# A change to a kernel

A Trainium2 kernel in raw Bass. Each change is traced through the code before it is run; then its result is given, and at the end why.

## The inputs

From the reference program:

~~~python
D_MODEL = 1024
BATCH = 1
SEQ = 256
DEPTH = 2
DEC_BATCH = 8
DEC_SEQ = 4
PAST_LEN = 2048
PAGE_SIZE = 128
N_MIXERS = 2
N_CONV_LAYERS = (DEPTH + N_MIXERS - 1) // N_MIXERS
N_RET_LAYERS = DEPTH // N_MIXERS
CONV_DIM = D_MODEL
CONV_WIDTH = 3
RET_HEADS = 4
RET_DK = D_MODEL // RET_HEADS
RET_DV = 2 * RET_DK
RET_CHUNK = 128
ROPE_BASE = 10000.0
N_MEM = 256
XA_HEADS = 4
XA_DIM = D_MODEL // XA_HEADS
XA_WIDTH = XA_HEADS * XA_DIM
N_GROUPS = 4
EXPERTS_PER_GROUP = 8
N_EXPERTS = N_GROUPS * EXPERTS_PER_GROUP
TOP_K_IN_GROUP = 2
EXPERT_FF = 256
EPS = 1e-6
CONV_MIX_W = 3 * CONV_DIM
CONV_IN = CONV_MIX_W + XA_WIDTH
CONV_OUT_IN = CONV_DIM + XA_WIDTH
RET_MIX_W = 2 * RET_HEADS * RET_DK + 2 * RET_HEADS * RET_DV
RET_IN = RET_MIX_W + XA_WIDTH
RET_OUT_IN = RET_HEADS * RET_DV + XA_WIDTH
kernel_name = 'hybrid_conv_retention_hmoe_step'
_drawn_inputs = setup_inputs
def setup_inputs(seed: int = 0) -> dict:
    key = jax.random.key(seed)
    ks = jax.random.split(key, 24)
    f32 = jnp.float32
    def nrm(k, shape, scale):
        return jax.random.normal(k, shape, f32) * scale
    return {
        'x_prompt': nrm(ks[0], (BATCH, SEQ, D_MODEL), 1.0),
        'x_sample': nrm(ks[1], (DEC_BATCH, DEC_SEQ, D_MODEL), 1.0),
        'state_conv': nrm(ks[2], (N_CONV_LAYERS, DEC_BATCH, CONV_WIDTH - 1, CONV_DIM), 1.0),
        'state_ret': nrm(ks[3], (N_RET_LAYERS, DEC_BATCH, RET_HEADS, RET_DK, RET_DV), 0.25),
        'cache_mem_k': nrm(ks[4], (DEPTH, DEC_BATCH, N_MEM, XA_HEADS, XA_DIM), 1.0),
        'cache_mem_v': nrm(ks[5], (DEPTH, DEC_BATCH, N_MEM, XA_HEADS, XA_DIM), 1.0),
        'mem_prompt': nrm(ks[6], (BATCH, N_MEM, D_MODEL), 1.0),
        'norm_mix': 1.0 + nrm(ks[7], (DEPTH, D_MODEL), 0.02),
        'norm_ffn': 1.0 + nrm(ks[8], (DEPTH, D_MODEL), 0.02),
        'mem_norm': 1.0 + nrm(ks[9], (DEPTH, D_MODEL), 0.02),
        'w_mem_kv': nrm(ks[10], (DEPTH, D_MODEL, 2 * XA_WIDTH), D_MODEL ** -0.5),
        'conv_w_in': nrm(ks[11], (N_CONV_LAYERS, D_MODEL, CONV_IN), D_MODEL ** -0.5),
        'conv_w': nrm(ks[12], (N_CONV_LAYERS, CONV_WIDTH, CONV_DIM), CONV_WIDTH ** -0.5),
        'conv_w_out': nrm(ks[13], (N_CONV_LAYERS, CONV_OUT_IN, D_MODEL), CONV_OUT_IN ** -0.5),
        'ret_w_in': nrm(ks[14], (N_RET_LAYERS, D_MODEL, RET_IN), D_MODEL ** -0.5),
        'ret_gn': 1.0 + nrm(ks[15], (N_RET_LAYERS, RET_HEADS * RET_DV), 0.02),
        'ret_w_out': nrm(ks[16], (N_RET_LAYERS, RET_OUT_IN, D_MODEL), RET_OUT_IN ** -0.5),
        'moe_w_group': nrm(ks[17], (DEPTH, D_MODEL, N_GROUPS), D_MODEL ** -0.5),
        'moe_w_router': nrm(ks[18], (DEPTH, D_MODEL, N_EXPERTS), D_MODEL ** -0.5),
        'moe_w_gate_up': nrm(ks[19], (DEPTH, N_EXPERTS, D_MODEL, 2 * EXPERT_FF), D_MODEL ** -0.5),
        'moe_w_down': nrm(ks[20], (DEPTH, N_EXPERTS, EXPERT_FF, D_MODEL), EXPERT_FF ** -0.5),
        'final_norm': 1.0 + nrm(ks[21], (D_MODEL,), 0.02),
    }
def setup_inputs(seed=0):
    import zlib
    import numpy as np
    out = dict(_drawn_inputs(seed))
    spreads = {}
    factors = {'mem_norm': 2.768, 'ret_gn': 3.099, 'final_norm': 2.752}
    for name, (base, spread) in spreads.items():
        noise = np.random.default_rng([zlib.crc32(name.encode()), seed]).standard_normal(out[name].shape)
        drawn = base * np.exp(spread * noise) if base else spread * noise
        out[name] = __import__('jax').numpy.asarray(drawn.astype(out[name].dtype))
    for name, factor in factors.items():
        out[name] = (out[name] * factor).astype(out[name].dtype)
    return out
~~~

## The kernel

This version passes the check below. Parts that the changes do not touch are left out, as marked.

~~~python
from contextlib import ExitStack
import numpy as np
import concourse.bass as bass
from concourse import mybir
F32 = mybir.dt.float32
I32 = mybir.dt.int32
U32 = mybir.dt.uint32
ALU = mybir.AluOpType
ACT = mybir.ActivationFunctionType
AX = mybir.AxisListType
P = 128
D = 1024
# ... lines 13 to 15 left out
T = TP + TD
# ... lines 17 to 21 left out
NE, NG = 32, 4
EPG = NE // NG
EPS = 1e-6
SLOT = 4096
R = 7
SPILL = 6
FILL = 1
CAP = 32
PASSES = -(-T // CAP)
PK = 4
PACKS = NE // PK
SPILL_PE = {"picked": 1, "turned": 2, "gate_up": 3, "gates_turned": 4, "act_turned": 5, "rows": 6}
SPILL_DVE = {"began": 1, "selected": 2, "gated": 3, "x_out": 7, "xt_out": 9, "gates_out": 10, "silu": 11, "act": 12,
             "actT_out": 13, "rows_out": 15, "added": 23}
STEP_PE, STEP_DVE = 14, 22
FIRST = ((0, 2), (2, 4), (4, 8))
PIECE = (0, 0, 1, 1, 2, 2, 2, 2)
BIG = 3.0e38
BLK = [(0, 128), (128, 128), (256, 32)]
# ... lines 41 to 47 stand in the diff
        out += [("gu", (l, i, c)) for c in range(4)]
        if l == 0 and i in MEMORY_IN:
            out.append(("kv1", MEMORY_IN[i]))
        out += [("dn", (l, i, n)) for n in range(2)]
    return out
HOLD = 3
RIN_BLOCKS = (2, 3, 5, 6, 8, 9, 11, 12)
SEQ_B = ([("rin", 0)]
         + [x for h in range(H) for x in [("rin", 3 * h + c) for c in (1, 2, 3)] + [("st", 2 * h + f) for f in range(2)]]
         + [("rin", 13)]
         + [("kc1", c) for c in range(4)] + [("vc1", c) for c in range(4)] + [("rout", c) for c in range(6)])
SEQ = SEQ_A + pack_sequence(0) + SEQ_B + pack_sequence(1)
EXTRA = {("gu", (0, 1, 1)): 0, ("gu", (0, 1, 2)): 4, ("gu", (1, 1, 1)): 1, ("gu", (1, 1, 2)): 2, ("gu", (1, 1, 3)): 3,
         ("gu", (0, 0, 3)): 5, ("gu", (1, 0, 3)): 6,
         ("dn", (1, 2, 1)): 8, ("gu", (1, 3, 0)): 9, ("dn", (0, 2, 1)): 10,
         ("dn", (0, 2, 0)): 11}
PARTS_AHEAD_OF = {("dn", (0, 0, 0)): ((("gu", (0, 1, 2)), 0), (("gu", (0, 0, 3)), 0)),
                  ("gu", (0, 1, 0)): ((("gu", (0, 1, 1)), 0), (("gu", (0, 1, 1)), 1)),
                  ("gu", (0, 1, 3)): ((("gu", (0, 0, 3)), 1), (("gu", (0, 1, 2)), 1)),
                  ("kv1", 0): ((("gu", (0, 0, 3)), 2), (("gu", (0, 1, 1)), 2)),
                  ("gu", (0, 3, 0)): ((("dn", (0, 2, 1)), 0), (("dn", (0, 2, 1)), 1),
                                      (("dn", (0, 2, 0)), 0), (("dn", (0, 2, 0)), 1)),
                  ("gu", (1, 0, 0)): ((("gu", (1, 1, 1)), 0), (("gu", (1, 1, 1)), 1), (("gu", (1, 0, 3)), 0),
                                      (("gu", (1, 1, 3)), 0), (("gu", (1, 1, 3)), 1)),
                  ("dn", (1, 1, 0)): ((("gu", (1, 1, 2)), 0), (("gu", (1, 0, 3)), 1)),
                  ("dn", (1, 1, 1)): ((("gu", (1, 0, 3)), 2), (("gu", (1, 0, 3)), 3), (("gu", (1, 0, 3)), 4)),
                  ("gu", (1, 3, 1)): ((("dn", (1, 2, 1)), 0), (("gu", (1, 3, 0)), 0))}
BY_HALVES = {("gu", (0, 1, 3)): 0, ("dn", (1, 1, 0)): 1}
HELD_BEFORE = {("dn", (1, 2, 1)): ("gu", (1, 1, 1)), ("gu", (1, 3, 0)): ("gu", (1, 1, 2)),
               ("dn", (0, 2, 1)): ("gu", (0, 1, 1)), ("dn", (0, 2, 0)): ("gu", (0, 1, 2))}
SPLIT = ("gu", (1, 2, 0))
RING = [name for name in SEQ if name not in EXTRA]
for held in range(HOLD + 1):
    RING.insert(RING.index(("rin", 0)) + 1 + R * held, ("held", held))
AT = {name: n for n, name in enumerate(RING)}
LOADS = {name: sum(1 for m in range(n % R, n + 1, R) if RING[m][0] != "held") for n, name in enumerate(RING)}
SPILL_AT = {("dn", (l, PACKS - 1, 1)): l for l in range(2)}
def constant_columns():
    cols = [("ident", P), ("ones", P), ("tri", P), ("cos", T), ("sin", T),
            ("decay", H * 2 * P), ("dmask", TD), ("inner", H * NS), ("tail", 2 * H), ("kvm", 2 * H), ("fold", P),
            ("neghalf", 3), ("thr", PASSES - 1), ("slots", CAP)]
    at, out = 0, {}
# ... lines 90 to 103 left out
def build(nc, a):
    with ExitStack() as ctx:
# ... lines 106 to 108 left out
        def S(name):
            if name not in sems:
                sems[name] = ctx.enter_context(nc.semaphore(name))
            return sems[name]
# ... lines 113 to 115 left out
        xT_ = sb("xT", KD * T)
# ... lines 117 to 119 left out
        bank = [ctx.enter_context(nc.psum_tensor(f"bank{i}", [P, 512], F32)) for i in range(8)]
        def C(name, rows=P):
            o, w = CC[name]
            return cst[0:rows, o:o + w]
# ... lines 124 to 126 left out
        def ar(off, n):
            return arena[:, off:off + n]
        def v3(ap, k):
            return ap.rearrange("p (k t) -> p k t", k=k)
        def v4(ap, o, k):
            return ap.rearrange("p (o k n) -> p o k n", o=o, k=k)
        HM1, KTO, VO, SQO, CATO, PHO, QMO = 0, 2048, 4096, 6144, 8448, 15360, 18688
        xT, hT = v3(xT_[:, :], KD), v3(hT_[:, :], KD)
# ... lines 135 to 142 left out
        qx = v3(ar(PHO, 8 * T), 8)
# ... lines 144 to 151 left out
        kept = v3(ar(PHO + 2752, T), 2)
        u_sb = v3(ar(PHO + 2752 + T, T), 2)
# ... lines 154 to 157 left out
        zr = v3(ar(PHO, 4 * T), 4)
        kept_r, u_r, rot2 = v3(ar(PHO + 4 * T, T), 2), v3(ar(PHO + 5 * T, T), 2), ar(PHO + 6 * T, T)
        full = [ar(SQO + 576 + 306 * i, 306) for i in range(2)]
        yc = [ar(SQO + 1188 + 288 * i, T) for i in range(2)]
        stc = v3(ar(PHO + 2304, 128), 8)
        cvp = v3(ar(PHO + 2432, 16), 8)
        cvs = v3(ar(PHO + 2448, 128), 8)
# ... lines 165 to 168 left out
        qTh, kTh = v3(ar(PHO, 576), 2), v3(ar(PHO + 576, 576), 2)
        vtok = v3(ar(PHO + 2304, 1024), 2)
        s1, on = v3(ar(HM1, 1024), 2), v3(ar(HM1 + 1024, 1024), 2)
        ktail, ST = v3(ar(SQO, 512), 2), ar(SQO + 512, 384)
        rot = ar(SQO + 896, 288)
        dec = CATO + 16 * T
        early = v3(ar(CATO + 2048, KD * T), KD)
        cosr, sinr = ar(SQO + 1184, T), ar(SQO + 1472, T)
        vdec, odec, ocr = ar(dec, 512), ar(dec + 512, 512), ar(dec + 1024, 512)
        kvar = [ar(dec + 1536 + 256 * i, 256) for i in range(2)]
        STd = ar(dec + 2048, TD)
        th = [ar(SQO + 1184 + 288 * i, T) for i in range(2)]
        bn6, mv, gv = small[:, 36:48], small[:, 48:52], small[:, 52:56]
        idle = small[0:1, 62:63]
        nrm = ar(PHO + 2752, 576)
        ms, rstd = nrm[:, 0:288], nrm[:, 288:576]
        ro = [PHO]
        def rt(n, dt=F32):
            x = ar(ro[0], n)
            ro[0] += n
# ... lines 189 to 202 stand in the diff
        cmx, cgt, npf = rt(1), rt(PASSES - 1), rt(1)
        rk = v3(rt(3 * NE), 3)
        router = rt(576)
        wr_sb, lpart = router[:, 0:288], router[:, 288:576]
        ms3, rstd3 = rt(3), rt(3)
        npass = small[:, 60:62].bitcast(I32)
        ROUTE = 1728
        assert ro[0] <= PHO + ROUTE and PHO + ROUTE + 3072 <= 20992
        XGO = CATO + 2048 + SLOT
        htok_ = v3(ar(PHO + ROUTE, 2048), 2)
        htok = [htok_[:, b, :] for b in range(2)]
        htok3 = ar(PHO + ROUTE + 2048, 256)
        yo_, xg_ = [ar(CATO + o, 1024) for o in (2048, 4096)], [ar(CATO + o, 1024) for o in (3072, 5120)]
        onehot = ar(SQO, 3 * P).rearrange("p (b c s) -> p b c s", b=3, c=PK)
        gated = ar(SQO + 384, 3 * P).rearrange("p (b c s) -> p b c s", b=3, c=PK)
        onehot_m, gated_m = v3(ar(SQO, 3 * P), 3), v3(ar(SQO + 384, 3 * P), 3)
        act_, tg = ar(SQO + 768, FF), ar(SQO + 1024, FF)
        actT = v3(ar(SQO + 1280, FF), 2)
# ... lines 221 to 229 left out
        def beside(name):
            half, waves = SLOT // 2, CC["cos"][0]
            return {0: (ar(CATO, half), ar(CATO + 4608, 1536), ar(CATO + 4096, 512)),
# ... lines 233 to 236 left out
                    5: (ar(PHO + ROUTE + 2304, 1536), ar(KTO + 1024, 1024), ar(SQO + 768, 1536)),
# ... lines 238 to 243 left out
        def first_half():
            waves = CC["cos"][0]
            return ar(PHO + ROUTE + 2304, 1536), cst[:, waves + 1088:waves + 1600]
# ... lines 247 to 272 left out
        def wait_used(eng, name):
            k, c = name
            if k in ("gu", "dn"):
                l, i, part = c
                eng.wait_ge(S("gu_sum" if k == "gu" else "y_sum"), (4 if k == "gu" else 2) * (PACKS * l + i) + part + 1)
                return
            sem, v = {"kv0": ("kv_sum", 2 * (c + 1)), "kv1": ("kv_sum", 8 + 2 * (c + 1)),
# ... lines 280 to 312 left out
            return OUT_FIRST[i] + OUT_ORDER[i][(what, c)]
        def tile_done(i, o):
            if o >= 4:
                return out_mixed(i, "tile", o)
            return out_mixed(i, "x21" if o < 2 else "x12", OUT_CHUNKS[i] - 2)
        def projected(i, c, p):
            return (0, 7 * 3 + 4, 7 * 3 + 4 + 7 * 5 + 4)[i] + 7 * c + p
        OUT_PRODUCT = {"p7": 1, "p1": 2, "p2": 3, "p6": 4, "p5": 5, "p4": 6, "p3": 7}
        def out_summed(i, what, c):
            return (0, 3 * 3 + 5 * len(RIN_BLOCKS))[i] + 3 * c + {"s3": 1, "s1": 2, "s4": 3}[what]
        def out_kept(i, c):
            return (CIN_KEPT, CIN_KEPT + 3 + 3 * len(RIN_BLOCKS))[i] + c + 1
        def out_quarter(i, c, q):
            return v4(slot(AT[(("cout", "rout")[i], c)] % R)[:, q * quarter:(q + 1) * quarter], 2, 4)
        def out_turned(i, b):
            at = ((CATO + 16 * T, KTO), (SQO, PHO + ROUTE, CATO))[i][b]
            return [v3(ar(at + 2 * T * n, 2 * T), 4) for n in range(4)]
        def out_banks():
            return [v3(bank[b][:, 0:T], 2) for b in (3, 2, 1, 4)]
# ... lines 332 to 338 stand in the diff
            return RIN_FIRST + 4 + 5 * RIN_BLOCKS.index(c) + ("c11", "u3", "c22", "c21", "c12").index(what) + 1
        def rin_kept(what, c):
            return CIN_KEPT + 3 + 3 * RIN_BLOCKS.index(c) + ("p1", "u2", "p5").index(what) + 1
        def rin_summed(what, c):
            return 3 * 3 + 5 * RIN_BLOCKS.index(c) + {"s3": 1, "s2": 3, "s1": 4, "s4": 5}[what]
        def rin_quarter(c, q):
            w = slot(AT[("rin", c)] % R)[:, q * quarter:(q + 1) * quarter]
            return [v3(w[:, 512 * o:512 * o + 512], 4) for o in range(2)]
        def rin_whole(c, q):
            return slot(AT[("rin", c)] % R)[:, q * quarter:(q + 1) * quarter]
        def quad_banks(h):
            return bank[4:8] if h == H - 1 else bank[0:4]
        def block_banks(c):
            return [v3(bank[b][:, 0:T], 2) for b in ((0, 1, 7, 4) if c % 3 == 2 else (0, 1, 2, 3))]
        def cin_quarter(c, q):
            return v4(slot(AT[("cin", c)] % R)[:, q * quarter:(q + 1) * quarter], 2, 4)
        def cin_banks(c):
            return [v3(bank[4 * (c % 2) + n][:, 0:T], 2) for n in range(4)]
        @block.sync
        def _(sp):
# ... lines 359 to 365 left out
            def source(name):
                k, c = name
                if k in ("kv0", "kv1"):
# ... lines 369 to 371 left out
                if k in ("gu", "dn"):
                    l, i, part = c
                    return a[k][((4 if k == "gu" else 2) * (PACKS * l + i)) + part]
                return a[k][c]
            def spill(L):
                sp.wait_ge(S(f"npass{L}"), 1)
                more = sp.value_load(npass[0:1, L:L + 1], min_val=0, max_val=PASSES - 1)
                with sp.If(more > 0):
                    sp.wait_ge(S("y_added"), KD * PACKS * (L + 1))
                    with sp.Fori(0, more) as p:
                        with sp.Fori(0, PACKS) as i:
                            sp.wait_ge(S(f"spill_dve{L}"), p * (STEP_DVE * PACKS) + i * STEP_DVE + SPILL_DVE["began"])
                            for j in range(SPILL):
                                src = a["gu"][bass.ds(i * 4 + (L * 4 * PACKS + j), 1)] if j < 4 else \
                                    a["dn"][bass.ds(i * 2 + (L * 2 * PACKS + j - 4), 1)]
# ... lines 387 to 435 left out
            for name in RING:
                for other, part in PARTS_AHEAD_OF.get(name, ()):
                    load_part(other, part)
                if name == ("gu", (1, 0, 0)):
# ... lines 440 to 470 left out
        def _(pe):
# ... lines 472 to 509 left out
            def attention(i):
# ... lines 511 to 531 left out
                def turn(q):
# ... lines 533 to 537 left out
                    for mb in range(2):
                        mm = pe.transpose(bank[3 + q % 2][:, mb * P:(mb + 1) * P], Pm[q % 2][:, mb * P:(mb + 1) * P],
                                          C("ident"))
# ... lines 541 to 592 left out
                for dt in range(2):
                    mm = pe.transpose(bank[0][:, dt * P:(dt + 1) * P], od[:, dt * P:(dt + 1) * P], C("ident"))
# ... lines 595 to 648 left out
            def partial_logits(i, k):
# ... lines 650 to 653 left out
                pe.matmul(bank[6][0:NG + NE, 0:T], wr[:, k, :], xT[:, k, :], start=(k == 0), stop=(k == KD - 2),
                          skip_group_check=True).then_inc(S("partial"), 1)
            def turn_scaled(i, k):
                if k >= 2:
                    pe.wait_ge(S("htok_out"), KD * i + k - 1)
                for b in range(2):
                    mm = pe.transpose(bank[5 + 2 * (k % 2)][:, b * P:(b + 1) * P], xT[:, k, b * P:(b + 1) * P],
                                      C("ident"))
# ... lines 662 to 665 left out
            def decode_rows(half):
                for g in range(4):
                    mm = pe.matmul(bank[5 + 2 * half][32 * g:32 * g + 32, 2 * P:3 * P], xT[:, 2 * g + half, TP:T],
                                   C("ident"), start=True, stop=True, skip_group_check=True)
                mm.then_inc(S("h_turned"), 1)
            def token_sums(k):
                for b in range(2):
                    pe.matmul(token_bank[:, b:b + 1], sq[:, k, b * P:(b + 1) * P], C("ones")[:, 0:1],
                              start=(k == 0 and b == 0), stop=(k == KD - 1), skip_group_check=True)
                for g in range(4):
                    mm = pe.matmul(token_bank[32 * g:32 * g + 32, 2:3], sq[:, k, TP:T], C("ones")[:, 0:1],
                                   start=False, stop=(k == KD - 1), skip_group_check=True)
                return mm
            def partial_sums(i):
                E = NG + NE
                pe.wait_ge(S("squares_added"), 2 * i + 3)
                pe.wait_ge(S("mixing"), tile_done(i, 4 + TOKEN_TILE))
                token_sums(0)
                pe.wait_ge(S("partial_out"), i + 1)
# ... lines 685 to 700 stand in the diff
                    pe.matmul(bank[3][:, :], C("ident"), xT_[:, 0:512], start=True, stop=True)
                pe.wait_ge(S("htok_out"), KD * (i + 1))
                pe.wait_ge(S("chosen"), 2 * i + 1)
                ranks = v3(bank[5][:, 0:4 * NE], 4)
                pe.matmul(ranks[:, 0:2, :], C("tri"), M[:, 0:2, :], start=True, stop=False, skip_group_check=True)
                pe.matmul(ranks[:, 1:3, :], C("ones"), M[:, 0:1, :].to_broadcast([P, 2, NE]), start=False,
                          stop=False, skip_group_check=True)
                pe.matmul(ranks[:, 2, :], C("ones"), M[:, 1, :], start=False, stop=False, skip_group_check=True)
                for g in range(4):
                    pe.matmul(ranks[32 * g:32 * g + 32, 2, :], C("tri", TD)[:, 0:TD], M[0:TD, 2, :], start=False,
# ... lines 711 to 717 stand in the diff
                                   stop=(bb == 2), skip_group_check=True)
                mm.then_inc(S("counted"), 1)
            def picked_decode():
                for m in range(4):
                    r = slice(32 * m, 32 * m + 32)
                    pe.matmul(bank[X_BANKS[m]][:, 0:256], onehot_m[r, 2, :], htok3[r, :], start=True, stop=False,
                              skip_group_check=True)
            def picked_prompt(m):
                for b in range(2):
                    mm = pe.matmul(bank[X_BANKS[m]][:, 0:256], onehot_m[:, b, :], htok[b][:, m * 256:(m + 1) * 256],
                                   start=False, stop=(b == 1), skip_group_check=True)
                return mm
            def gate_up_landed(L, i, c):
                name = ("gu", (L, i, c))
                if name in EXTRA:
                    pe.wait_ge(*beside_in(name))
                    return blocks(beside(name))
                if name in BY_HALVES:
# ... lines 736 to 740 left out
            def down_landed(L, i, n):
                name = ("dn", (L, i, n))
# ... lines 743 to 773 left out
            def turn_gates():
                for b, (t0, n) in enumerate(BLK):
                    mm = pe.transpose(bank[7][:, t0:t0 + n], gated_m[0:n, b, :], C("ident", n)[:, 0:n])
                return mm
            def turn_act():
                for f in range(2):
                    mm = pe.transpose(bank[3][:, f * P:(f + 1) * P], act_[:, f * P:(f + 1) * P], C("ident"))
                return mm
            def turn_picked(n, src):
                for k in range(4):
                    mm = pe.transpose(bank[n][:, k * P:(k + 1) * P], src[:, (4 * n + k) * P:(4 * n + k + 1) * P],
                                      C("ident"))
                return mm
            def spread(L, o, b):
                return pe.matmul(bank[b][:, 0:T], yo_[L][:, o * P:(o + 1) * P], GT, start=True, stop=True)
            def experts(L):
                def pick(i):
                    pe.wait_ge(S("selected"), PACKS * L + i + 1)
                    if i >= 2:
                        pe.wait_ge(S("y_out_a"), PACKS * L + i - 1)
                        pe.wait_ge(S("y_out_d"), PACKS * L + i - 1)
# ... lines 795 to 805 stand in the diff
                        if o == 0:
                            pe.wait_ge(S("y_out_a"), PACKS * L + i + 1)
                        if o == 0 and i:
                            pe.wait_ge(S("y_added"), KD * PACKS * L + KD * i)
                        if o == 4:
                            pe.wait_ge(S("y_out_d"), PACKS * L + i + 1)
                        if o == 6 and L == 1 and i == PACKS - 1:
                            pe.wait_ge(S("y_out_a"), 2 * PACKS + 1)
                        if o == 1 and i != PACKS - 2:
                            pe.wait_ge(S("actT_out"), PACKS * L + min(i + 2, PACKS))
                        if o >= 3:
                            pe.wait_ge(S("y_added"), KD * PACKS * L + KD * i + o - 2)
                        spread(L, o, SPREAD[i == PACKS - 2][o % 3]).then_inc(S("spread"), 1)
                def last_quarters():
                    i = PACKS - 1
                    pe.wait_ge(S("last_half"), 16)
                    down_quarter(0, slot(AT[RING[-1]] % R)).then_inc(S("y_sum"), 1)
                    down_quarter(1, landed(pe, RING[-1])).then_inc(S("y_sum"), 1)
                    combine(i, (4, 5))
                    pe.wait_ge(S("squares_added"), 6)
                    final_sums((0,), "squared", KD * NORM["final"])
# ... lines 827 to 834 stand in the diff
                        more = pe.value_load(npass[0:1, L:L + 1], min_val=0, max_val=PASSES - 1)
                    if i >= 2:
                        pe.wait_ge(S("y_added"), KD * PACKS * L + KD * (i - 1))
                    for c in range(4):
                        if c < 2:
                            pe.wait_ge(S("xt_out_a"), 4 * (PACKS * L + i) + 2 * c + 2)
                        if c == 2:
                            pe.wait_ge(S("xt_out_d"), PACKS * L + i + 1)
                        if c == 2 and i == PACKS - 1:
                            combine(i - 1, range(0, 5))
# ... lines 845 to 850 stand in the diff
                        pick(i + 1)
                    if i == 0:
                        pe.wait_ge(S(f"npass{L}"), 1)
                    if L == 0 and i in MEMORY_IN:
                        j = 2 * MEMORY_IN[i]
                        if j:
                            pe.wait_ge(S("kv1_out"), j)
                        memory_kv(1, j)
                        memory_kv(1, j + 1)
                    pe.wait_ge(S("gated"), PACKS * L + i + 1)
                    if i:
                        pe.wait_ge(S("gt_out"), PACKS * L + i)
                    turn_gates().then_inc(S("gt_turned"), 1)
                    if L == 0 and i in MEMORY_IN:
                        pe.wait_ge(S("kv1_out"), 2 * MEMORY_IN[i] + 2)
                    pe.wait_ge(S("act_ready"), PACKS * L + i + 1)
                    turn_act().then_inc(S("act_turned"), 1)
                    if i and i < PACKS - 1:
                        combine(i - 1)
                    if i + 1 < PACKS:
                        turn_x(i + 1)
# ... lines 872 to 879 left out
                with pe.If(more > 0):
                    pe.wait_ge(S("y_added"), KD * PACKS * L + KD * PACKS)
                    with pe.Fori(0, more) as p:
                        with pe.Fori(0, PACKS) as i:
                            it = p * PACKS + i
                            pe.wait_ge(S(f"spill_dve{L}"), it * STEP_DVE + SPILL_DVE["selected"])
                            picked_decode()
                            for m in range(4):
                                mm = picked_prompt(m)
                            mm.then_inc(S(f"spill_pe{L}"), 1)
                            pe.wait_ge(S(f"spill_dve{L}"), it * STEP_DVE + SPILL_DVE["x_out"])
                            turn_picked(0, xg_x)
                            turn_picked(1, xg_x).then_inc(S(f"spill_pe{L}"), 1)
# ... lines 893 to 1081 left out
            def keys_and_scores(h):
# ... lines 1083 to 1085 left out
                for c in range(2):
                    for dt in range(2):
                        mm = pe.transpose(bank[7][:, (2 * c + dt) * P:(2 * c + dt + 1) * P],
                                          kTh[:, dt, c * P:(c + 1) * P], C("ident"))
# ... lines 1090 to 1105 left out
                for dt in range(2):
                    for j in range(4):
                        mm = pe.matmul(bank[5][32 * j:32 * j + 32, dt * P:(dt + 1) * P], kTh[:, dt, dec_t],
                                       C("ident"), start=True, stop=True, skip_group_check=True)
# ... lines 1110 to 1143 left out
            def turn_outputs(h):
                for c in range(2):
                    pe.wait_ge(S("r_normed"), 2 * h + c + 1)
                    for e in range(4):
                        mm = pe.transpose(bank[5 + c][:, e * P:(e + 1) * P], on[:, c, e * P:(e + 1) * P], C("ident"))
# ... lines 1149 to 1162 left out
            def last_drained(c, o):
# ... lines 1164 to 1166 left out
                if o == 2:
                    pe.wait_ge(S("r_normed"), 9)
                    pe.wait_ge(S("d_state"), 16 * H)
                    for e in range(4):
                        mm = pe.transpose(bank[7][:, e * P:(e + 1) * P], on[:, 0, e * P:(e + 1) * P], C("ident"))
# ... lines 1172 to 1181 left out
        def _(act):
# ... lines 1183 to 1202 left out
            def keep_out(i):
                top, side, third, fifth = out_banks()
                for c in range(OUT_CHUNKS[i] - 1):
# ... lines 1206 to 1208 left out
                    act.activation(out_u[i], top, ACT.Copy).then_inc(S("kept"), 1)
            def residual_squares(i):
                keep_out(i)
                for k in range(KD):
                    if k:
                        rows_out(i, k - 1)
                    if k == KD - 1:
                        act.wait_ge(S("partial"), (KD - 1) * (i + 1))
                        act.activation(lpart[0:NG + NE, :], bank[6][0:NG + NE, 0:T], ACT.Copy) \
# ... lines 1218 to 1284 left out
            def route(i):
# ... lines 1286 to 1294 left out
                for b in range(3):
                    act.activation(g4[:, b, :], lg4[:, b, :], ACT.Exp, bias=ng[:, b:b + 1],
                                   scale=rstd3[:, b:b + 1], accum_out=gs[:, b:b + 1]).then_inc(S("gate_exps"), 1)
                act.wait_ge(S("gate_maxima"), 2 * i + 2)
                for b in range(3):
                    act.activation(e8[:, b, :], em8[:, b, :], ACT.Exp, bias=ne[:, b:b + 1],
                                   scale=rstd3[:, b:b + 1], accum_out=es[:, b:b + 1]).then_inc(S("gate_exps"), 1)
            def experts(L):
                xg, yo = xg_[L], yo_[L]
                def picked_out(i):
                    for m in (0, 2):
                        act.wait_ge(S("x_picked"), 4 * PACKS * L + 4 * i + m + 1)
                        act.activation(xg[:, m * 256:(m + 1) * 256], bank[X_BANKS[m]][:, 0:256], ACT.Copy) \
                           .then_inc(S("xg_out_a"), 1)
                def turned_out(i):
                    act.wait_ge(S("xg_turned"), 2 * PACKS * L + 2 * i + 1)
                    for k in range(4):
                        act.activation(xgT[:, k, :], bank[0][:, k * P:(k + 1) * P], ACT.Copy,
                                       scale=G(f"ffn{L}")[:, k:k + 1]).then_inc(S("xt_out_a"), 1)
                picked_out(0)
                turned_out(0)
                for i in range(PACKS):
# ... lines 1317 to 1321 left out
                    if i + 1 < PACKS:
                        picked_out(i + 1)
                    if L == 0 and i in MEMORY_IN:
                        memory_ahead(2 * MEMORY_IN[i], 2 * MEMORY_IN[i] + 1)
# ... lines 1326 to 1329 left out
                    if i + 1 < PACKS:
                        turned_out(i + 1)
# ... lines 1332 to 1435 left out
        def _(dve):
# ... lines 1437 to 1535 left out
            def residual(i):
                V_(dve.memset(lg4, 0.0))
                top, side, third, fifth = out_banks()
                for c in range(OUT_CHUNKS[i] - 1):
# ... lines 1540 to 1557 left out
                    dve.tensor_tensor(out_u[i], out_u[i], third, ALU.add).then_inc(S("mixing"), 1)
                    dve.wait_ge(S("mixing"), out_mixed(i, "w", c))
                    dve.tensor_tensor(both, both, out_u[i].unsqueeze(2).to_broadcast([P, 2, 2, half_t]), ALU.add) \
# ... lines 1561 to 1584 left out
            def route(i):
                dve.wait_ge(S("logits"), i + 1)
                V_(dve.tensor_reduce(gmax, rlg, AX.X, ALU.max))
                V_(dve.tensor_tensor(pen, rlg, gmax.unsqueeze(2).to_broadcast([P, 3, NG]), ALU.is_equal))
                V_(dve.scalar_tensor_tensor(out=pen, in0=C("slots")[:, 0:NG].unsqueeze(1).to_broadcast([P, 3, NG]),
                                            scalar=-float(NE + 1), in1=pen, op0=ALU.add, op1=ALU.mult))
                V_(dve.tensor_reduce(gf, pen, AX.X, ALU.min))
                V_(dve.tensor_tensor(pen, pen, gf.unsqueeze(2).to_broadcast([P, 3, NG]), ALU.not_equal))
                V_(dve.scalar_tensor_tensor(out=lem, in0=pen.unsqueeze(3).to_broadcast([P, 3, NG, EPG]), scalar=-BIG,
                                            in1=rle.rearrange("p b (g e) -> p b g e", g=NG),
                                            op0=ALU.mult, op1=ALU.add))
                lemf = lem.rearrange("p b g e -> p b (g e)")
                for b in range(3):
                    dve.max(em8[:, b, :], lemf[:, b, :]).then_inc(S("top"), 1)
                for b in range(3):
                    dve.wait_ge(S("top"), 3 * i + b + 1)
                    ins = dve.max_index(ei8[:, b, :], em8[:, b, :], lemf[:, b, :])
                V_(ins)
                V_(dve.tensor_scalar(ef, ei8[:, :, 0:2], 1.0, None, ALU.add))
                V_(dve.tensor_tensor(oh, C("slots").unsqueeze(1).unsqueeze(1).to_broadcast([P, 3, 2, NE]),
                                     ef.unsqueeze(3).to_broadcast([P, 3, 2, NE]), ALU.is_equal))
                dve.tensor_tensor(M, oh[:, :, 0, :], oh[:, :, 1, :], ALU.add).then_inc(S("chosen"), 1)
                dve.tensor_copy(lg4[:, 0:2, :], rlg[:, 0:2, :])
                dve.tensor_copy(lg4[0:TD, 2, :], rlg[0:TD, 2, :]).then_inc(S("chosen"), 1)
                dve.wait_ge(S("chosen"), 2 * i + 1)
                dve.wait_ge(S("ranks"), i + 1)
                ranks = v3(bank[5][:, 0:4 * NE], 4)
                dve.scalar_tensor_tensor(out=rk[:, 0:2, :], in0=ranks[:, 0:2, :], scalar=1.0, in1=M[:, 0:2, :],
                                         op0=ALU.add, op1=ALU.mult)
                V_(dve.tensor_copy(M[:, 2, :], ranks[:, 3, :]))
                V_(dve.scalar_tensor_tensor(out=rk[:, 2, :], in0=ranks[:, 2, :], scalar=1.0, in1=M[:, 2, :],
                                            op0=ALU.add, op1=ALU.mult))
            def gates_known(i):
                dve.wait_ge(S("rstd_tok"), i + 1)
                dve.scalar_tensor_tensor(out=ng, in0=gmax, scalar=-1.0, in1=rstd3, op0=ALU.mult, op1=ALU.mult) \
                   .then_inc(S("gate_maxima"), 1)
                dve.scalar_tensor_tensor(out=ne, in0=em8[:, :, 0], scalar=-1.0, in1=rstd3, op0=ALU.mult, op1=ALU.mult) \
                   .then_inc(S("gate_maxima"), 1)
                dve.wait_ge(S("gate_exps"), 6 * i + 6)
                V_(dve.reciprocal(es, es))
                V_(dve.tensor_tensor(pe2, e8[:, :, 0:2], es.unsqueeze(2).to_broadcast([P, 3, 2]), ALU.mult))
                V_(dve.tensor_tensor(fr, pe2[:, :, 0], pe2[:, :, 1], ALU.add))
                V_(dve.tensor_tensor(fr, fr, gs, ALU.mult))
                V_(dve.reciprocal(fr, fr))
                V_(dve.tensor_scalar(fr, fr, 0.5, None, ALU.mult))
                V_(dve.tensor_tensor(pe2, pe2, fr.unsqueeze(2).to_broadcast([P, 3, 2]), ALU.mult))
                for k in range(2):
                    V_(dve.tensor_tensor(prod[:, :, k, :], oh[:, :, k, :],
                                         pe2[:, :, k].unsqueeze(2).to_broadcast([P, 3, NE]), ALU.mult))
                V_(dve.tensor_tensor(Gm, prod[:, :, 0, :], prod[:, :, 1, :], ALU.add))
            def passes_known(i):
                dve.wait_ge(S("counted"), i + 1)
                V_(dve.tensor_reduce(cmx[0:1, :], bank[4][0:1, 0:NE], AX.X, ALU.max))
                V_(dve.tensor_scalar(cgt[0:1, :], C("thr")[0:1, :], cmx[0:1, 0:1], None, ALU.is_lt))
                V_(dve.tensor_reduce(npf[0:1, :], cgt[0:1, :], AX.X, ALU.add))
                dve.tensor_copy(npass[0:1, i:i + 1], npf[0:1, :]).then_inc(S(f"npass{i}"), 1)
            def chosen_slots(e):
                return dve.tensor_tensor(onehot, C("slots").unsqueeze(1).unsqueeze(1).to_broadcast([P, 3, PK, CAP]),
                                         rk[:, :, bass.ds(e, PK)].unsqueeze(3).to_broadcast([P, 3, PK, CAP]),
                                         ALU.is_equal)
# ... lines 1645 to 1654 left out
                g = G(f"ffn{L}")[:, 4 * n:4 * n + 4].unsqueeze(2).to_broadcast([P, 4, P])
                return dve.tensor_tensor(dst[:, 4 * n:4 * n + 4, :], v3(bank[n][:, :], 4), g, ALU.mult)
            def experts(L):
                xg, yo = xg_[L], yo_[L]
                def select(i):
                    chosen_slots(PK * i).then_inc(S("selected"), 1)
                def gates(i):
                    dve.wait_ge(S("selected"), PACKS * L + i + 1)
                    slot_gates(PK * i).then_inc(S("gated"), 1)
                def picked_out(i):
                    for m in (1, 3):
                        dve.wait_ge(S("x_picked"), 4 * PACKS * L + 4 * i + m + 1)
                        dve.tensor_copy(xg[:, m * 256:(m + 1) * 256], bank[X_BANKS[m]][:, 0:256]).then_inc(S("xg_out_d"), 1)
                def turned_out(i):
                    dve.wait_ge(S("xg_turned"), 2 * PACKS * L + 2 * i + 2)
                    gained_rows(L, 1, xgT).then_inc(S("xt_out_d"), 1)
                def add_pack(i, part=range(KD)):
                    for o in part:
# ... lines 1673 to 1682 stand in the diff
                for i in range(PACKS):
                    if i == PACKS - 1:
                        dve.wait_ge(S(f"npass{L}"), 1)
                        more = dve.value_load(npass[0:1, L:L + 1], min_val=0, max_val=PASSES - 1)
                    if i == PACKS - 1:
                        add_pack(i - 1)
                    dve.wait_ge(S("tanh"), PACKS * L + i + 1)
                    silu_up(lambda ins: V_(ins)).then_inc(S("act_ready"), 1)
                    if i + 1 < PACKS:
                        picked_out(i + 1)
                    dve.wait_ge(S("act_turned"), PACKS * L + i + 1)
                    dve.tensor_copy(actT, v3(bank[3][:, 0:FF], 2)).then_inc(S("actT_out"), 1)
                    if i and i < PACKS - 1:
                        add_pack(i - 1)
                    if i + 1 < PACKS:
                        turned_out(i + 1)
                        dve.wait_ge(S("gt_turned"), PACKS * L + i + 1)
                        gates(i + 1)
# ... lines 1701 to 1718 left out
                with dve.If(more > 0):
                    dve.wait_ge(S("y_added"), KD * PACKS * L + KD * PACKS)
                    dve.memset(cmx[0:1, :], 0.0).then_inc(S(f"spill_dve{L}"), 1)
                    with dve.Fori(0, more) as p:
                        dve.tensor_scalar(rk, rk, -float(CAP), None, ALU.add).then_inc(S(f"spill_shift{L}"), 1)
                        with dve.Fori(0, PACKS) as i:
# ... lines 1725 to 1727 left out
                            dve.wait_ge(S(f"spill_dve{L}"), it * STEP_DVE + SPILL_DVE["selected"])
# ... lines 1729 to 2017 left out
        def _(pool):
# ... lines 2019 to 2036 left out
            def route(i):
# ... lines 2038 to 2041 left out
                for c in range(OUT_CHUNKS[i] - 1):
                    other_sums(i, c)
                    if c == 0:
                        pool.wait_ge(S("router_in"), 16 * (i + 1))
                        pool.tensor_tensor(v3(wr_sb, KD), v3(wr_sb, KD),
                                           G(f"ffn{i}").unsqueeze(2).to_broadcast([P, KD, NG + NE]), ALU.mult) \
# ... lines 2048 to 2127 left out
def constants():
# ... lines 2129 to 2134 left out
    put("ident", np.eye(P))
# ... lines 2136 to 2163 left out
def lay_out(x):
# ... lines 2165 to 2199 left out
    o["wr"] = np.ascontiguousarray(w.reshape(2, KD, P, NG + NE).transpose(0, 2, 1, 3).reshape(2, P, KD * 36))
    o["gu"] = np.ascontiguousarray(x["moe_w_gate_up"].reshape(2, PACKS, PK, 4, 2, P, 2 * FF)
# ... lines 2202 to 2205 left out
    o["dn"] = w.reshape(4 * PACKS, P, SLOT)
# ... lines 2207 to 2230 left out
~~~

## The check

Each version is built for the chip and then run in the instruction-level simulator with its race detector on. The run must end, and the outputs must be finite and agree with the reference within bounds. A version can fail by a data race, a semaphore race, a deadlock, NaN or inf, wrong values, a read of memory that it has not written, or a refusal by the build. The simulator fills memory that was never written with NaN and refuses most reads of bytes that still belong to an earlier tile. The race detector takes semaphore waits and drains, with what follows from them, as order. Queue order serves between TensorE's matmuls and transposes, except in the row-tile case below; on another engine it does not order a compute instruction's write after an earlier compute instruction's read, whatever the distance. It also counts as data races, when nothing orders them, two engines on one PSUM bank and 32-partition quadrant, reads included; two matmuls from different row tiles of one tiling mode into one bank and quadrant; and two Pool instructions in which different Q7 cores both read or both write the same 16 partitions, the cores being counted from each operand's start partition. A wait on an engine's compute instruction covers its earlier compute instructions. Most reads of SBUF or PSUM bytes last written under another tensor's name are refused, padding included.

## Change 1, to the kernel above

~~~diff
--- before.py
+++ after.py
@@ -41,7 +41,7 @@
 LOGG = [float(np.log1p(-np.exp2(-5.0 - h))) for h in range(H)]
 SEQ_A = ([("kv0", c) for c in range(4)] + [("cin", c) for c in range(8)] + [("kc0", c) for c in range(4)]
          + [("vc0", c) for c in range(4)] + [("cout", c) for c in range(4)])
-MEMORY_IN = {1: 0, 2: 1, 4: 2, 5: 3}
+MEMORY_IN = {2: 0, 4: 1, 5: 2, 6: 3}
 def pack_sequence(l):
     out = []
     for i in range(PACKS):
@@ -189,14 +189,15 @@
             return x if dt == F32 else x.bitcast(dt)
         rlx = v3(bank[0][:, 0:120], 3)
         rlg, rle = rlx[:, :, 0:NG], rlx[:, :, NG:NG + NE]
+        lem = rt(96).rearrange("p (b g e) -> p b g e", b=3, g=NG)
+        pen, ef, gf = v3(rt(12), 3), v3(rt(6), 3), rt(3)
+        ro[0] = PHO + 256
         em8, e8 = (v3(rt(24), 3) for _ in range(2))
         ei8 = v3(rt(24, U32), 3)
         g4, lg4 = v3(rt(12), 3), v3(rt(12), 3)
-        gmax, gf, ng, ne, gs, es, fr = (rt(3) for _ in range(7))
-        pen = v3(rt(12), 3)
-        lem = rt(96).rearrange("p (b g e) -> p b g e", b=3, g=NG)
-        ef, pe2, idxf = (v3(rt(6), 3) for _ in range(3))
-        assert ro[0] == PHO + 243
+        gmax, ng, ne, gs, es, fr = (rt(3) for _ in range(6))
+        pe2 = v3(rt(6), 3)
+        assert ro[0] == PHO + 376
         oh = rt(192).rearrange("p (b k e) -> p b k e", b=3, k=2)
         prod = rt(192).rearrange("p (b k e) -> p b k e", b=3, k=2)
         M, Gm = v3(rt(96), 3), v3(rt(96), 3)
@@ -332,7 +333,7 @@
         LAST_BANKS = (1, 4, 2, 3)
         TOKEN_TILE = 0
         token_bank = bank[LAST_BANKS[TOKEN_TILE]]
-        out_u = (v3(ar(PHO + 2752 + T, T), 2), v3(ar(PHO + 243, T), 2))
+        out_u = (v3(ar(PHO + 2752 + T, T), 2), v3(ar(PHO + 376, T), 2))
         def rin_count(c, p):
             return sum(7 if d in RIN_BLOCKS else 4 for d in range(c)) + p
         def rin_mixed(what, c):
@@ -685,16 +686,21 @@
                 for b, (t0, n) in enumerate(BLK):
                     pe.matmul(bank[0][0:n, 40 * b:40 * b + E], lpart[0:E, t0:t0 + n], C("ident", E)[:, 0:E],
                               start=(b == 0), stop=False, skip_group_check=True)
+            def fill(out, n):
+                pe.matmul(out[:, 0:n], C("ident"), xT_[:, 0:n], start=True, stop=True)
             def last_sums(i):
                 E, k = NG + NE, KD - 1
                 wr = v3(wr_sb, KD)
+                fill(bank[4], 384)
                 pe.wait_ge(S("mixing"), tile_done(i, k))
                 for b, (t0, n) in enumerate(BLK):
                     mm = pe.matmul(bank[0][0:n, 40 * b:40 * b + E], xT[:, k, t0:t0 + n], wr[:, k, :],
                                    start=False, stop=True, skip_group_check=True)
                 mm.then_inc(S("logits"), 1)
+                fill(bank[4], 128)
                 pe.wait_ge(S("squared"), KD * NORM[f"ffn{i}"] + KD)
                 token_sums(k).then_inc(S("ffn_sums"), 1)
+                fill(bank[4], 128)
                 turn_scaled(i, k)
             def route(i):
                 for _ in range(FILL):
@@ -711,7 +717,8 @@
                               stop=True, skip_group_check=True)
                 pe.matmul(ranks[:, 3, :], C("fold", TD), M[0:TD, 2, :], start=False, stop=True,
                           skip_group_check=True).then_inc(S("ranks"), 1)
-                pe.matmul(bank[3][:, :], C("ident"), xT_[:, 0:512], start=True, stop=True)
+                for _ in range(2):
+                    fill(bank[3], 448)
             def count_chosen():
                 for bb, (t0, n) in enumerate(BLK):
                     mm = pe.matmul(bank[4][:, 0:NE], C("ones", n), M[0:n, bb, :], start=(bb == 0),
@@ -795,11 +802,20 @@
                     picked_decode()
                     for m in range(4):
                         picked_prompt(m).then_inc(S("x_picked"), 1)
+                def turn_half(i, n):
+                    pe.wait_ge(S("xg_out_a"), 2 * PACKS * L + 2 * i + n + 1)
+                    pe.wait_ge(S("xg_out_d"), 2 * PACKS * L + 2 * i + n + 1)
+                    turn_picked(n, xg_[L]).then_inc(S("xg_turned"), 1)
                 def turn_x(i):
                     for n in range(2):
-                        pe.wait_ge(S("xg_out_a"), 2 * PACKS * L + 2 * i + n + 1)
-                        pe.wait_ge(S("xg_out_d"), 2 * PACKS * L + 2 * i + n + 1)
-                        turn_picked(n, xg_[L]).then_inc(S("xg_turned"), 1)
+                        turn_half(i, n)
+                def first_rows():
+                    pe.wait_ge(S("selected"), PACKS * L + 1)
+                    picked_decode()
+                    for m in range(3):
+                        picked_prompt(m).then_inc(S("x_picked"), 1)
+                    turn_half(0, 0)
+                    picked_prompt(3).then_inc(S("x_picked"), 1)
                 def combine(i, part=range(KD)):
                     pe.wait_ge(S("gt_out"), PACKS * L + i + 1)
                     for o in part:
@@ -827,8 +843,7 @@
                     combine(i, (6, 7))
                     final_sums(range(4, KD), "squared", KD * NORM["final"]).then_inc(S("final_sum"), 1)
                 pe.wait_ge(S("htok_scaled"), 3 * (L + 1))
-                pick(0)
-                turn_x(0)
+                first_rows()
                 for i in range(PACKS):
                     if i == PACKS - 1:
                         pe.wait_ge(S(f"npass{L}"), 1)
@@ -845,6 +860,8 @@
                         if c == 3 and i == PACKS - 1:
                             combine(i - 1, range(5, KD))
                         gate_up_chunk(c, gate_up_landed(L, i, c), xgT).then_inc(S("gu_sum"), 1)
+                        if i == 0 and c == 0:
+                            turn_half(0, 1)
                     if i == 0:
                         count_chosen()
                     if i + 1 < PACKS:
@@ -1673,10 +1690,10 @@
                         dve.wait_ge(S("spread"), KD * PACKS * L + KD * i + o + 1)
                         add_rows(o, SPREAD[i == PACKS - 2][o % 3]).then_inc(S("y_added"), 1)
                 select(0)
+                picked_out(0)
+                turned_out(0)
                 gates_known(L)
                 gates(0)
-                picked_out(0)
-                turned_out(0)
                 dve.wait_ge(S("gated"), PACKS * L + 1)
                 select(1)
                 passes_known(L)
~~~

### Trace

1. The diff in order.
- `MEMORY_IN` moves the kv1 chunks from packs 1, 2, 4, 5 to packs 2, 4, 5, 6, which changes `RING`, `AT` and the slots.
- The routing scratch is re-laid: `lem`, `pen`, `ef`, `gf` come first, then `ro[0]` is set to PHO+256; `idxf` is dropped and the assert becomes 376.
- `out_u[1]` moves from PHO+243 to PHO+376.
- A helper `fill` appears, with three fills of bank 4 in `last_sums` and two fills of bank 3 in `route`.
- PE gains `turn_half` and `first_rows`; the start of `experts` uses `first_rows()`, and `turn_half(0, 1)` follows gate-up chunk 0 of pack 0.
- DVE moves `picked_out(0)` and `turned_out(0)` ahead of `gates_known(L)` and `gates(0)`.

2. The ring for layer 0 after the change. `pack_sequence` emits gu 0..3, then kv1 where due, then dn 0..1, and the names in `EXTRA` drop out. Counting from gu(0,0,0) as 0: 1 gu(0,0,1), 2 gu(0,0,2), 3 dn(0,0,0), 4 dn(0,0,1), 5 gu(0,1,0), 6 gu(0,1,3), 7 dn(0,1,0), 8 dn(0,1,1), 9 gu(0,2,0), 10 gu(0,2,1), 11 gu(0,2,2), 12 gu(0,2,3), 13 kv1 0. Before the change, kv1 0 stood at 7. With R = 7, entry n takes the slot of entry n-7; no "held" entry falls in this stretch, as those begin after `("rin", 0)`.

3. Who depends on the position of kv1 0? `PARTS_AHEAD_OF` is unchanged: `("kv1", 0): ((("gu", (0, 0, 3)), 2), (("gu", (0, 1, 1)), 2))`. The sync engine runs `for name in RING:` and issues `load_part(other, part)` when it reaches that name. gu(0,0,3) is `EXTRA` index 5, whose three areas are 1536, 1024 and 1536 columns. They sum to 4096, one full chunk, so part 2 is the last 1536 columns. It is therefore issued only after the loop has passed entries 7 to 12.

4. Can the sync engine get there in time? Entries 7, 8 and 9 reuse the slots of gu(0,0,0), gu(0,0,1) and gu(0,0,2), which need `gu_sum` 1, 2 and 3. PE reaches those in chunks 0, 1 and 2 of pack 0. Entry 10 reuses the slot of dn(0,0,0), for which `wait_used` gives `y_sum` >= 2*0+0+1 = 1. PE produces that in the down product of pack 0, after all four gate-up chunks, since the product needs the turned activation of that pack. Chunk 3 runs `gate_up_landed(0, 0, 3)`, which is in `EXTRA` and executes `pe.wait_ge(*beside_in(name))`. Its count is in left-out lines, but the blocks returned span all three areas. The sync engine waits for `y_sum` 1 before issuing part 2, and PE waits for part 2 before it can give `y_sum` 1. This is a closed cycle. At the old position 7 the parts went out before any wait on a down chunk.

5. Could gu(0,1,1) part 2 be late too? It is needed at chunk 1 of pack 1. Entry 12 needs only gu(0,1,0) to be used, which is earlier on PE. That one alone would close no cycle.

6. The new start of the experts for L = 0. PE emits picks m = 0, 1, 2 (`x_picked` 3), then `turn_half(0, 0)` waits for `xg_out_a` >= 1 and `xg_out_d` >= 1, and only then gives pick 3 (`x_picked` 4). ACT's `picked_out(0)` takes m = 0 and 2, needing 1 and 3, both available. DVE's takes m = 1 (needs 2, available) and m = 3 (needs 4). The second turn follows chunk 0, which needs `xt_out_a` 2, obtainable from `xg_turned` 1. Among these alone the order works.

7. Where does ACT stand when it must give `xg_out_a` 1? ACT's `route(i)` contains `act.wait_ge(S("gate_maxima"), 2 * i + 2)` before the second group of exponentials. `picked_out(0)` belongs to ACT's `experts(L)`. The call lines are left out; the names and the data flow put `route` ahead of `experts`. The `gate_maxima` increments come from DVE's `gates_known(L)`, which now stands after `picked_out(0)` and `turned_out(0)`. DVE blocks on `x_picked` 4, PE blocks on `xg_out_a` 1, and ACT blocks on `gate_maxima` 2. That is a second closed cycle, independent of the ring. In the old order DVE gave `gate_maxima` before any pick was needed, and PE's `pick(0)` emitted all four without asking ACT.

8. Scratch sizes. `lem` 96 + `pen` 12 + `ef` 6 + `gf` 3 = 117, below 256. From 256: 24+24 = 48, `ei8` 24, `g4` and `lg4` 24, six vectors of 3 = 18, `pe2` 6, in all 120, so 376. The assert holds. `out_u[1]` at PHO+376 spans 288 columns, to 664, over `oh` and part of `prod`, which are written only once the router's logits exist. `lg4` at 328..339 is zeroed early by the residual, and lies below 376. The arena assert on `ROUTE` = 1728: the total grows by 133, and the earlier total of 243 + 192 + 192 + 96 + 96 + 1 + 7 + 1 + 96 + 576 + 6 = 1506 becomes 1639. It fits.

9. The fills. Bank 4 is tile 5's bank in `LAST_BANKS`, drained before xT tile 5 is complete. The partial logits on the same PE queue read that tile ahead of `last_sums`, though their wait is in left-out lines. Each fill is at most 448 fp32 columns, within one 2 KiB bank, and is its own start/stop group. `count_chosen` later restarts bank 4 with its own start flag, and PE writes land in issue order per the Trainium skill's PSUM page. The operands `ident` and `xT_` are fp32 SBUF, legal for TensorE. No failure is forced here.

10. Weighing. Two cycles are found: part 2 of gu(0,0,3) behind a wait on dn(0,0,0), and DVE's picks ahead of the maxima ACT needs. The second would stop the run at the head of layer 0's experts, and the first at chunk 3 of pack 0 even without it. Both hold on every schedule, as each rests on in-order queues. No race was found that precedes them. The forecast is that the version hangs.

Verdict before the run: it deadlocks (chance of passing: 3 in 100).

### Result

The version deadlocked.

~~~text
DeadlockException: Deadlock detected!
simulate(): machine quiescent with 17 timeline(s) still parked — deadlock:
  core 0 I-142: parked on SemWait { wait: SyncWait { sync_type: semaphore, id: 130, ant_name: Some("gu_sum"), wait_mode: sem_ge_imm, wait_value: Some(1), wait_reg: None }, receive_overhead_ns: 0 }
  core 0 I-1832: parked on SemWait { wait: SyncWait { sync_type: semaphore, id: 187, ant_name: Some("xg_out_a"), wait_mode: sem_ge_imm, wait_value: Some(1), wait_reg: None }, receive_overhead_ns: 12 }
  core 0 I-6190: parked on SemWait { wait: SyncWait { sync_type: semaphore, id: 236, ant_name: Some("gate_maxima"), wait_mode: sem_ge_imm, wait_value: Some(1), wait_reg: None }, receive_overhead_ns: 4 }
  core 0 I-7623: parked on SemWait { wait: SyncWait { sync_type: semaphore, id: 186, ant_name: Some("x_picked"), wait_mode: sem_ge_imm, wait_value: Some(4), wait_reg: None }, receive_overhead_ns: 7 }
[cut]
~~~

## Trying a fix

Steps 7 and 4 found both faults. The message shows step 7's: PE on `xg_out_a` 1, DVE on `x_picked` 4, ACT on `gate_maxima` 1, the first of its counts. `gu_sum` 1 is the sync engine at entry 7, one wait before step 4's cycle.

~~~diff
--- before.py
+++ after.py
@@ -65,5 +65,5 @@
                   ("gu", (0, 1, 0)): ((("gu", (0, 1, 1)), 0), (("gu", (0, 1, 1)), 1)),
                   ("gu", (0, 1, 3)): ((("gu", (0, 0, 3)), 1), (("gu", (0, 1, 2)), 1)),
-                  ("kv1", 0): ((("gu", (0, 0, 3)), 2), (("gu", (0, 1, 1)), 2)),
+                  ("dn", (0, 1, 0)): ((("gu", (0, 0, 3)), 2), (("gu", (0, 1, 1)), 2)),
                   ("gu", (0, 3, 0)): ((("dn", (0, 2, 1)), 0), (("dn", (0, 2, 1)), 1),
                                       (("dn", (0, 2, 0)), 0), (("dn", (0, 2, 0)), 1)),
@@ -1632,5 +1632,5 @@
                 V_(dve.scalar_tensor_tensor(out=rk[:, 2, :], in0=ranks[:, 2, :], scalar=1.0, in1=M[:, 2, :],
                                             op0=ALU.add, op1=ALU.mult))
-            def gates_known(i):
+            def maxima_known(i):
                 dve.wait_ge(S("rstd_tok"), i + 1)
                 dve.scalar_tensor_tensor(out=ng, in0=gmax, scalar=-1.0, in1=rstd3, op0=ALU.mult, op1=ALU.mult) \
@@ -1638,4 +1638,5 @@
                 dve.scalar_tensor_tensor(out=ne, in0=em8[:, :, 0], scalar=-1.0, in1=rstd3, op0=ALU.mult, op1=ALU.mult) \
                    .then_inc(S("gate_maxima"), 1)
+            def gates_known(i):
                 dve.wait_ge(S("gate_exps"), 6 * i + 6)
                 V_(dve.reciprocal(es, es))
@@ -1691,4 +1692,5 @@
                         add_rows(o, SPREAD[i == PACKS - 2][o % 3]).then_inc(S("y_added"), 1)
                 select(0)
+                maxima_known(L)
                 picked_out(0)
                 turned_out(0)
~~~

Both maxima now precede DVE's first pick wait, so ACT can finish its exponentials and copy picks 0 and 2; the remaining gate arithmetic stays late. The two loads return to entry 7, ahead of the wait for `gu_sum` 1, where they stood before the change. No semaphore count changes. The risk is a fault the deadlock hid: left-out banks of the picks and gate-up sums, the moved scratch, or the fills. That leaves a pass likely but unsure. Chance of passing: 73 in 100.

The patched version passed the check.

The run confirms the two mends together: the maxima now precede the picks on DVE, and the two loads go out at entry 7. It tested neither mend alone, and the patched version was not run on a chip. The patch cures the fault and keeps the late gate arithmetic; only the two small maxima operations go back ahead of the picks. Moving the whole of `gates_known(L)` up would be another place to mend. "one wait before step 4's cycle" is false: entries 7, 8 and 9 wait for `gu_sum` 1, 2 and 3. Reading entry 7 from the message is a guess at left-out lines.

## Why change 1 failed

The deciding rule is that a wait holds everything behind it on its queue, so engines that each wait for a later instruction of another cannot move. It is in the code's waits; the Trainium skill's PSUM page adds that the ScalarE and VectorE queues are strict FIFO. Before the change, `gates_known` stood ahead of the picks on DVE, and `pick(0)` issued all four without asking ACT. A chip would hang too, since none of the three waits of this cycle can be met.

The trace in hindsight. Step 7 decided it; ACT's place rested on left-out call lines, and the message bears it out. Its "ACT blocks on `gate_maxima` 2" is false: ACT is parked on 1.

Step 8: "`lg4` at 328..339" is false; `g4` is there and `lg4` is at 340..351. The "1 + 7 + 1" should be 1 + 8 + 1, as PASSES is 9, so the totals are 1507 and 1640, still below 1728.

Step 4's ring cycle was not reached: the failing run stopped with `gu_sum` still short of 1. It rests partly on left-out `beside_in` counts. The patched version does not have it, since `("dn", (0, 1, 0))`, entry 7, now triggers the parts, ahead of any wait on `y_sum`. No run had one cycle mended and the other left.

To carry over. When a consumer's copies are moved ahead of another computation on one queue, list every semaphore which that computation increments, and check whether the engines feeding those copies wait on it, directly or through another engine. Here PE feeds DVE's picks and waits on ACT, and it is ACT that waits on `gate_maxima`. When a name in a load ring moves, recheck the loads keyed to that name.
